# A change to a kernel

A Trainium2 kernel in raw Bass. Each change is traced through the code before it is run; then its result is given, and at the end why.

## The inputs

From the reference program:

~~~python
D_MODEL = 1024
BATCH = 1
SEQ = 1024
DEPTH = 1
N_MIXERS = 2
N_HYENA_LAYERS = (DEPTH + N_MIXERS - 1) // N_MIXERS
N_NA_LAYERS = DEPTH // N_MIXERS
GRID_W = 64
RMS_EPS = 1e-6
HY_SHORT_CONV = 3
HY_EMB_DIM = 33
HY_N_BANDS = (HY_EMB_DIM - 1) // 2
HY_FILTER_WIDTH = 64
HY_FAST_DECAY_PCT = 0.3
HY_SLOW_DECAY_PCT = 1.5
HY_DECAY_TARGET = 1e-2
NA_HEADS = 16
NA_HEAD_DIM = D_MODEL // NA_HEADS
NA_KH = 8
NA_KW = 16
FFN_HIDDEN = -(-8 * D_MODEL // (3 * 256)) * 256
CTX_LEN = 256
GLA_HEADS = 4
GLA_DK = 128
GLA_DV = 256
GLA_KW = GLA_HEADS * GLA_DK
GLA_VW = GLA_HEADS * GLA_DV
GATE_RANK = 16
GATE_NORM = 16.0
CHUNK = 64
ROPE_BASE = 10000.0
POOL_WINDOWS = (2, 4, 8, 16)
POOL_GROUPS = 4
POOL_W = D_MODEL
POOL_GW = POOL_W // POOL_GROUPS
EPS = 1e-6
IN_SPLITS = (GLA_KW, GLA_KW, GLA_VW, GLA_VW, GATE_RANK, GATE_RANK, POOL_W, POOL_W, D_MODEL, D_MODEL)
D_IN = 2 * GLA_KW + 2 * GLA_VW + 2 * GATE_RANK + 2 * POOL_W + 2 * D_MODEL
_drawn_inputs = setup_inputs
def setup_inputs(seed=0):
    out = dict(first_inputs(seed))
    for name, value in second_inputs(seed + 1).items():
        if name != "x":
            out[name + "_2"] = value
    return out
def setup_inputs(seed=0):
    import zlib
    import numpy as np
    out = dict(_drawn_inputs(seed))
    spreads = {}
    factors = {'norm_mix': 2.866,
     'norm_ffn': 10.955,
     'norm_final': 7.892,
     'hy_b_in': 3.208,
     'hy_conv_b': 3.071,
     'hy_f_b1': 8.0,
     'hy_f_b2': 8.0,
     'hy_f_b3': 8.0,
     'hy_f_freq': 8.0,
     'hy_decay': 3.054,
     'b_mod_2': 4.713,
     'hy_b_out': 8.0,
     'ctx_2': 3.375,
     'gla_norm_g_2': 5.334,
     'pool_scale_2': 5.01}
    for name, (base, spread) in spreads.items():
        noise = np.random.default_rng([zlib.crc32(name.encode()), seed]).standard_normal(out[name].shape)
        drawn = base * np.exp(spread * noise) if base else spread * noise
        out[name] = __import__('jax').numpy.asarray(drawn.astype(out[name].dtype))
    for name, factor in factors.items():
        out[name] = (out[name] * factor).astype(out[name].dtype)
    return out
~~~

## The kernel

This version passes the check below. Parts that the changes do not touch are left out, as marked.

~~~python
from contextlib import ExitStack
import numpy as np
import concourse.bass as bass
from concourse import mybir
F32 = mybir.dt.float32
F32R = mybir.dt.float32r
ACT = mybir.ActivationFunctionType
ALU = mybir.AluOpType
ds = bass.ds
P = 128
D = 1024
T = 1024
KT = D // P
TC = 256
# ... lines 15 to 21 stand in the diff
NCH = T // CH
NCC = TC // CH
GATE_NORM = 16.0
CLAMP = 40.0 * GATE_NORM
# ... lines 26 to 29 left out
PAD = 8
# ... lines 31 to 57 left out
def inv_rows(e):
    return max(o for o, j in enumerate(INV) if j[0] == "rows" and j[1] <= 128 * e < j[1] + j[2])
PAIRS = N2 // 2
# ... lines 61 to 67 left out
def sfwd_aux(*job):
    return len([j for j in SFWD[:SFWD.index(job)] if j[0] != "panel"]) + 1
# ... lines 70 to 77 left out
def ztap_aux(*job):
    return len([j for j in ZTAP[:ZTAP.index(job)] if j[0] != "panel"]) + 1
PHASES = [("mlp0", 1, 0), ("zin0", 1, 1), ("zin1", 1, 1), ("norm1", 1, 0), ("zin2", 1, 1), ("mlp1", 1, 0),
          ("zin3", 1, 1), ("mlp2", 1, 0), ("ztap", len(ZTAP), len(ZPANELS)), ("sfwd", len(SFWD), X0_SFWD),
          ("spec", 0, 0), ("inv", len(INV), 0), ("wout", 8, 8), ("first", 1, 1), ("norm2", 1, 0), ("second", 3, 3)]
for _f in range(2, S_END + 1):
# ... lines 84 to 92 stand in the diff
    if _f % 2 == 0:
        RING += [("d", _f - 2, _i) for _i in range(4)]
def item(kind, j, i=0):
    return RING.index((kind, j, i))
Q_JUMP = item("f", S_END - 1)
# ... lines 98 to 101 left out
for _j in range(0, S_END, 2):
# ... lines 103 to 105 left out
PHASES += [("norm3s", 1, 0), ("lrx", 1, 0), ("norm3", 1, 0), ("lr", 1, 1), ("heads", HJ * HEADS, HP * HEADS), ("mixa", 8, 8),
# ... lines 107 to 110 left out
TS = T // 2
J0, N0, A0 = {}, {}, {}
_j = _n_ = 0
for _name, _jobs, _pan in PHASES:
# ... lines 115 to 120 left out
RING_PANELS = N0[f"f{S_END}"] - N0[f"f{S_FIRST}"]
assert N0[f"f{S_FIRST}"] % 2 == 0 and QSLOT[-1] == 3
assert N0["wout"] % 2 == 0
assert V_PANEL % 2 == 0 and HP % 2 == 0
_a = 0
AUX = {"norm1": 1, "mlp0": 1, "mlp1": 1, "mlp2": 1, "ztap": 2 * N2, "sfwd": len(SFWD) - X0_SFWD, "inv": len(INV), "norm2": 1,
       "norm3s": 1, "normc": 1, "lrx": 1, "heads": HA * HEADS, "pool": 8, "norm4": 1, "norm5": 1}
# ... lines 128 to 136 left out
    def wait(self, but=0):
        self.eng.wait_ge(self.sem, self.base + (self.n - but))
    def link(self, ins):
        self.do(ins)
        self.wait()
# ... lines 142 to 146 left out
def program(nc, d, out):
    ctx = ExitStack()
    with ctx:
# ... lines 150 to 152 left out
        def sem(name):
            return ctx.enter_context(nc.semaphore(name))
# ... lines 155 to 161 left out
        RA = RH + 65536
        RX = RA + 65536
        RT = RX + 32768
        assert o_small + 568 <= o_raw and RT + 18880 <= nc.sbuf_usable_end
        K = 1024
# ... lines 167 to 179 left out
        H = at("H", [P, 2, KT, T], RH, F32R)
# ... lines 181 to 190 left out
        crep = at("crep", [P, 2 * D], RA + 56 * K)
# ... lines 192 to 194 left out
        Hf = H[:, :, :, :].bitcast(F32)
        T2h = at("T2h", [P, 2, 4, TS], RA, F32R)
        T2t = at("T2t", [P, 2, 4, TS], RA)
        T3h = at("T3h", [P, 2, 4, TS], RA + 32 * K, F32R)
        T3t = at("T3t", [P, 2, 4, TS], RA + 32 * K)
        T4h = [at("T4hi", [P, 4, TS], RA + 24 * K, F32R), at("T4lo", [P, 4, TS], RA + 56 * K, F32R)]
        T4t = at("T4t", [P, 4, TS], RA + 56 * K)
        S1w, S2w = (at(f"S{x + 1}w", [P, 4, P], RT + 4 * K + 2 * K * x) for x in range(2))
# ... lines 203 to 212 left out
        S = at("S", [P, KT, T], RA)
# ... lines 214 to 231 left out
        CX = at("CX", [P, KT, TC], RA + 56 * K)
        cxacc = at("cxacc", [P, TC], RA + 31 * K)
# ... lines 234 to 254 left out
        OE, SZA, SGA = [KD[0], KD[1]], BB, ROT
        SS = [at("SF", [P, DV], RT + 16 * K), at("SB", [P, DV], RT + 17 * K)]
# ... lines 257 to 259 left out
        W_U = T + 2 * PAD
# ... lines 261 to 283 left out
        panel_done, aux_done = sem("panel_done"), sem("aux_done")
        evac = [sem(f"evac{s}") for s in range(4)]
        act_chain, dve_chain = sem("act_chain"), sem("dve_chain")
# ... lines 287 to 310 left out
        class NormSems:
            def __init__(self, tag, chain=True, split=True, tiles=True):
# ... lines 313 to 317 left out
                if split:
                    self.hi, self.lo = sem(f"hi_{tag}"), sem(f"lo_{tag}")
        n1, n2 = NormSems("mix", tiles=False), NormSems("ffn", tiles=False)
        n3, ncx, n4 = NormSems("x2"), NormSems("ctx"), NormSems("fin2", split=False)
# ... lines 322 to 328 left out
        silu_c = sem("silu_c")
        mod_in = [sem(f"mod_in{m}") for m in range(2)]
        crep_in = vec_in
        mod_used = sem("mod_used")
# ... lines 333 to 349 left out
        skip_made, y_made, y_hi, y_lo = sem("skip_made"), sem("y_made"), sem("y_hi"), sem("y_lo")
        xr_in = sem("xr_in")
        gx_hi, gx_lo, gx0 = n2.hi, n2.lo, KT
# ... lines 353 to 355 left out
        sg_made, ff_prod, ff_hi, ff_lo = (sem(x) for x in ("sg_made", "ff_prod", "ff_hi", "ff_lo"))
        q_hi, q_lo, q_done, q_sum = (arg_made, 3), (tabs_made, N2), (decay_made, N2), (hb_made, 1)
        v1_made, u_made, d_out = (tap_sum, N2), (c_made, 24), (s_made, KT)
        t_sum, t_hi, t_lo = (skip_made, KT), (y_made, KT), (sn_made, PAIRS)
        t1_sum, t1_lo = (y_hi, KT), (y_lo, KT)
        gate_part, silu_part = (n1.sq, KT), (n1.acc, KT + 2)
# ... lines 362 to 367 stand in the diff
            kind, j, i = RING[m]
            if kind == "d":
                return quarter(wraw, i)
            return {0: quarter(wraw, 0), 2: quarter(wraw, 3), 5: quarter(wraw, 1)}[i]
        def panel_of(kind, j):
            return N0[f"{kind}{j}"]
        def raw_landed(n):
            return raw_in[n % 2], 16 * (n // 2 + 1)
        def d_done(j, o):
            if ("d", j, 0) in RING:
                return past(q_done, item("d", j, o // 2) + 1) if o % 2 else past(d_out, D_OUTS[j] + o // 2 + 1)
# ... lines 379 to 381 left out
        def a_tile(f):
            return 4 + f % 2 if f < S_END else f - S_END
        def gate_panel(f):
            return ("first", 0) if f == 0 else ("second", 1) if f == 1 else (f"f{f}", 0)
        def up_panel(f):
            return ("second", 0) if f == 0 else ("second", 2) if f == 1 else (f"f{f}", 1)
        x_spilled, rot_in, cx_in = sem("x_spilled"), sem("rot_in"), sem("cx_in")
# ... lines 389 to 424 left out
        def heads_pe(pe, h, free, panel_mm, first=False):
# ... lines 426 to 585 left out
        def heads_act(act, h, ch, first=False, last=False):
# ... lines 587 to 616 left out
            act.wait_ge(hi_made if first else split_made, h * HP + V_PANEL)
# ... lines 618 to 661 left out
            for e in range(2):
                act.wait_ge(panel_done, h * HP + (N0["heads"] + 5 + e))
                A_(SZA[e][:, :], p(21 + e)[:, :], ACT.Silu).then_inc(evac[slot("heads", 21 + e)], 1)
# ... lines 665 to 697 left out
        def heads_dve(dve, h, ch, first=False, last=False):
# ... lines 699 to 836 left out
            if last:
                for q in range(2):
# ... lines 839 to 841 left out
                    V_.tensor_tensor(A[:, 1, O_ORDER[q], :], TT[q][:, :], A[:, 0, O_ORDER[q], :].bitcast(F32),
                                     ALU.subtract).then_inc(za_lo, 1)
# ... lines 844 to 858 left out
        def _(sp):
# ... lines 860 to 867 left out
            for k in range(2):
                sp.dma_start(X[:, k, :], xv[:, k, :]).then_inc((cx_in, x_in[0])[k], 16)
# ... lines 870 to 882 left out
            def modp(f):
                if f >= 2:
                    sp.wait_ge(mod_used, f - 1)
                sp.dma_start((mw if f < 16 else TT[2:4])[f % 2][:, :], d["modp"][f, :, :]).then_inc(mod_in[f % 2], 16)
            def conditions(crep=crep):
                sp.dma_start(crep[:, :], d["cvec"].to_broadcast([P, 2 * D])).then_inc(crep_in, 16)
            panels(2, 4)
            sp.wait_ge(n1.lo, KT)
# ... lines 891 to 941 left out
            for m in range(N2):
# ... lines 943 to 949 left out
                if m == 11:
# ... lines 951 to 956 left out
                    sp.wait_ge(split_made, N0["wout"])
# ... lines 958 to 967 left out
            sp.wait_ge(panel_done, N0["wout"])
# ... lines 969 to 975 left out
            n = N0["wout"]
# ... lines 977 to 979 left out
            panel(n + 1, (n + 1) % 2)
            sp.wait_ge(ended["pe"], 1)
            sp.wait_ge(ended["act"], 1)
# ... lines 983 to 992 stand in the diff
                for m in fs:
                    if m + 2 < 16:
                        loads.setdefault(N0[f"f{f}"] + 3 + (m - fs[0]) // 2, []).append(m + 2)
            def ff_panel(n):
                name = [x for x, _, k in PHASES if k and N0[x] <= n][-1]
                q = n - N0[name]
                if name == "down2":
# ... lines 1000 to 1007 left out
                    f = int(name[1:])
                    panel(n, n % 2, down_rows[f // 8] - 2 * FPARTS[f // 8] + 2 * (f % 8) + q)
            def split_panels(lo, hi):
# ... lines 1011 to 1025 stand in the diff
            for f in range(S_FIRST, S_END):
                n = N0[f"f{f}"] + 2
                ring_panel(n + 1, "f", f, 2)
                ring_panel(n, "f", f, 5)
                if f % 2 == 0:
# ... lines 1031 to 1038 stand in the diff
            n = N0["lr"]
            for q in range(2):
                sp.wait_ge(split_made, n + q - 1)
                panel(n + q, (n + q) % 2)
# ... lines 1043 to 1102 left out
        def _(pool):
# ... lines 1104 to 1109 left out
            def pair(i, quick=False):
                for s in range(2):
# ... lines 1112 to 1117 left out
                    nc.gpsimd.tensor_tensor(wlo[:, s, :, :], wraw[:, s, :, :], whi[:, s, :, :].bitcast(F32),
                                            ALU.subtract).then_inc(split_made, 1)
            def rest(pairs_lo, pairs_hi):
                with pool.Fori(pairs_lo, pairs_hi) as i:
                    pair(i)
            rest(1, N0["wout"] // 2)
# ... lines 1124 to 1133 left out
            sub, add = ALU.subtract, ALU.add
            tt = nc.gpsimd.tensor_tensor
            def split(n):
                s = n % 2
                pool.wait_ge(*raw_landed(n))
                pool.wait_ge(panel_done, n - 1)
                nc.gpsimd.tensor_copy(whi[:, s, :, :], wraw[:, s, :, :]).then_inc(hi_made, 1)
                pool.wait_ge(hi_made, n + 1)
                tt(wlo[:, s, :, :], wraw[:, s, :, :], whi[:, s, :, :].bitcast(F32), sub).then_inc(split_made, 1)
            n_sum = 0
            def sum_(out, a, b, op):
                nonlocal n_sum
                tt(out, a, b, op).then_inc(t_sum[0], 1)
                n_sum += 1
                return n_sum
            def summed(n):
                pool.wait_ge(*past(t_sum, n))
            def moving_sums(k):
                sum_(T3t[:, 1, k, :], Hf[:, 0, k, TS:T], Hf[:, 1, k, TS:T], add)
                n = sum_(T3t[:, 0, k, :], Hf[:, 0, k + 4, TS:T], Hf[:, 1, k + 4, TS:T], add)
# ... lines 1154 to 1161 stand in the diff
                summed(n)
                return sum_(T4t[:, k, :], T4t[:, k, :], T2t[:, 1, k, :], sub)
# ... lines 1164 to 1170 stand in the diff
                n = sum_(Ht[:, 1, k, TS:T], Hf[:, 0, k, TS:T], Hf[:, 1, k, TS:T], add)
                summed(n)
                n = sum_(Ht[:, 0, k, TS:T], Hf[:, 0, k, 0:TS], Hf[:, 1, k, 0:TS], add)
                summed(n)
                return sum_(Ht[:, 1, k, TS:T], Ht[:, 1, k, TS:T], Ht[:, 0, k, TS:T], sub)
            def first_low(k):
                pool.wait_ge(*past(t_hi, 12 + k + 1))
                tt(H[:, 1, k, TS:T], Ht[:, 1, k, TS:T], Hf[:, 0, k, TS:T], sub).then_inc(t_lo[0], 1)
            def weight_sums(f):
                n, q = panel_of("f", f), 4 * (f - S_FIRST)
                pool.wait_ge(*raw_landed(n + 1))
                if f > S_FIRST:
                    pool.wait_ge(*past(q_lo, item("f", f - 1, 6) + 1))
                tt(S1w[:, :, :], quarter(wraw, 2), quarter(wraw, 3), add).then_inc(q_sum[0], 1)
                pool.wait_ge(*raw_landed(n))
                pool.wait_ge(*past(q_sum, q + 1))
                tt(S2w[:, :, :], S1w[:, :, :], quarter(wraw, 0), sub).then_inc(q_sum[0], 1)
                tt(S3w[:, :, :], quarter(wraw, 0), quarter(wraw, 2), sub).then_inc(q_sum[0], 1)
            def low(m, src):
# ... lines 1190 to 1200 stand in the diff
                low(m + 3, S1w[:, :, :])
                pool.wait_ge(*past(q_sum, q + 3))
                low(m + 4, S3w[:, :, :])
                low(m + 5, raw_quarter(m + 5))
# ... lines 1205 to 1237 stand in the diff
                if f % 2 == 0:
                    m = item("d", f - 2)
                    for i in range(4):
                        low(m + i, raw_quarter(m + i))
            pool.sem_inc(hi_made, RING_PANELS)
            pool.sem_inc(split_made, RING_PANELS)
            n = N0[f"f{S_END}"]
            pool.wait_ge(*past(q_done, item("f", S_END - 1, 3) + 1))
            for k in range(4):
                pool.dma_start(H[:, :, k, TS:T], b12[:, :, k, :]).then_inc(b12_back[0], 16)
            for u in range(2):
                pool.wait_ge(*raw_landed(n + u))
# ... lines 1250 to 1253 left out
            rest(N0[f"d{S_END - 2}"] // 2, N0["lr"] // 2)
            split(N0["lr"])
            pool.wait_ge(n3.acc, KT + 1)
            split(N0["heads"])
            n = N0["heads"] + 1
            pool.wait_ge(*raw_landed(n))
# ... lines 1260 to 1263 left out
            split(n + 1)
# ... lines 1265 to 1267 left out
            rest(V_PANEL // 2 + HEADS * HP // 2, NSPLIT // 2)
# ... lines 1269 to 1277 left out
        def _(pe):
# ... lines 1279 to 1283 left out
            def panel_mm(p, ws, act, width, nk, ready=None, order=range(KT), part=range(KT), pair=(whi, wlo)):
                last = None
                step = min(512, width)
                for q, k in enumerate(order[:nk]):
                    if q not in part:
                        continue
                    if ready is not None:
                        pe.wait_ge(ready[0], ready[1] + q + 1)
# ... lines 1292 to 1297 left out
            def panel_jobs(phase, trips, act, nk=8, ready=None, per=4, order=range(KT)):
                n0 = N0[phase]
                with pe.Fori(0, trips) as i:
                    for u in range(per):
                        pe.wait_ge(split_made, i * per + (n0 + u + 1))
                        free(phase, u, i, per)
                        panel_mm(ps[slot(phase, u)], (n0 + u) % 2, act, T, nk, ready, order).then_inc(panel_done, 1)
# ... lines 1305 to 1325 left out
            def mlp(phase, u, w, src, ready):
                free(phase, u)
                pe.wait_ge(*ready)
# ... lines 1329 to 1521 left out
            def hidden(f):
                ph = f"f{f}"
                for u in range(2):
                    n = N0[ph] + u
                    pe.wait_ge(split_made, n + 1)
                    free(ph, u)
                    p = ps[slot(ph, u)]
                    if f == S_END and u == 0:
                        for c, ks in ((0, range(KT)), (1, (4, 5, 6, 7, 0, 1, 2, 3))):
                            for q, k in enumerate(ks):
                                if c and k == 0:
                                    pe.wait_ge(*past(b12_back, 64))
                                for w, a in ((whi, 0), (whi, 1), (wlo, 0)):
                                    last = mm(p[:, c * TS:(c + 1) * TS], w[:, n % 2, k, :], H[:, a, k, c * TS:(c + 1) * TS],
                                              start=(q == 0 and w is whi and a == 0), stop=(q == KT - 1 and w is wlo))
                    else:
                        last = panel_mm(p, n % 2, H, T, 8)
                    last.then_inc(panel_done, 1)
            def down(j):
                ph, ring = f"d{j}", ("d", j, 0) in RING
                for o in range(KT):
                    if ring:
                        m = item("d", j, o // 2)
# ... lines 1545 to 1553 left out
                    for k in range(2):
                        if o == 0:
                            pe.wait_ge(ff_lo, j + k + 1)
                        for w, a in ((whi, 0), (whi, 1), (wlo, 0)):
                            for c in range(2):
                                last = mm(ps[slot(ph, o)][:, c * TS:(c + 1) * TS], w[:, ws, c0 + k, :],
                                          A[:, a, 4 + k, c * TS:(c + 1) * TS],
                                          start=(k == 0 and w is whi and a == 0), stop=(k == 1 and w is wlo))
                    last.then_inc(d_done(j, o)[0], 1)
            def seven(f):
                ph, m0, q = f"f{f}", item("f", f), f - S_FIRST
# ... lines 1565 to 1570 left out
                            last = mm(bank, w[:, s // 2, 4 * (s % 2) + k, :], moving(r, k),
                                      start=(k == 0 and w is whi and r == 0), stop=(k == 3 and w is wlo))
                    last.then_inc(q_done[0], 1)
                free(ph, 0)
# ... lines 1575 to 1586 stand in the diff
                pe.wait_ge(*past(v1_made, q + 1))
                product(5, a[:, 0:TS], lambda r, k: H[:, r, k + 4, 0:TS])
                pe.wait_ge(*past(u_made, 2 * q + 2))
                product(6, a[:, TS:T], lambda r, k: H[:, r, k + 4, TS:T])
            for f in range(2, S_END + 1):
                if S_FIRST <= f < S_END:
                    seven(f)
                else:
# ... lines 1595 to 1604 stand in the diff
            pe.wait_ge(split_made, N0["lr"] + 1)
            free("lrx", 0)
            ws = N0["lr"] % 2
# ... lines 1608 to 1635 left out
            pe.wait_ge(ncx.lo, KT)
# ... lines 1637 to 1703 left out
        def _(act):
            A_ = nc.scalar.activation
            ch = Steps(act, act_chain)
            def square(n, src, k, ring=TT):
                act.wait_ge(n.acc, k + 1)
                A_(ring[k % 2][:, :], src, ACT.Square).then_inc(n.sq, 1)
# ... lines 1710 to 1713 left out
            def norm_hi(n, hi, shift, ring=TT):
                for k in range(KT):
                    act.wait_ge(n.h, k + 1)
                    A_(hi(k), ring[k % 2][:, :], ACT.Identity, bias=shift(k)).then_inc(n.hi, 1)
            def h_hi(k):
                return H[:, 0, k, :]
            def gained_hi(n, src, dst, gain):
                A_(dst, src, ACT.Copy, scale=gain).then_inc(n.hi, 1)
            act.wait_ge(vec_in, 16)
            ch.link(A_(fbf[:, :], vec[:, VEC["f_b1"]:VEC["f_b1"] + 3], ACT.Copy, scale=vcol("f_freq")))
            for k in range(KT):
                act.wait_ge(x_in[k // 2] if k else cx_in, 16)
# ... lines 1726 to 1869 left out
            def residual_squares(ph, n, src, gain=None):
                with act.Fori(0, 2) as i:
                    for u in range(4):
                        e = i * 4 + u
                        x = src[:, ds(e, 1), :].rearrange("p a t -> p (a t)")
# ... lines 1875 to 1881 left out
            residual_squares("wout", n2, X, "norm_ffn")
            rsqrt(n2)
            act.wait_ge(n2.rb, 1)
            A_(TT[3][:, :], ps[slot("norm2", 0)][:, :], ACT.Copy).then_inc(evac[slot("norm2", 0)], 1)
            def ff_silu(f):
                ph, u = gate_panel(f)
                act.wait_ge(evac[slot(ph, u)], turn(ph, u) + 1)
                A_(TT[0][:, :], TT[0][:, :], ACT.Silu).then_inc(sg_made, 1)
            def ff_high(f):
                if 2 <= f < S_END:
                    act.wait_ge(*d_done(f - 2 - f % 2, KT - 1))
                elif a_tile(f) >= 4 and f > 1:
# ... lines 1894 to 1903 stand in the diff
                A_(H[:, 0, k, TS:T], Ht[:, 1, k, TS:T], ACT.Copy).then_inc(t_hi[0], 1)
            def high(m):
                kind, j, i = RING[m]
                n = panel_of(kind, j)
                if kind == "d":
                    act.wait_ge(*raw_landed(n + i // 2))
                    src = raw_quarter(m)
                elif i in (0, 2, 5):
                    act.wait_ge(*raw_landed(n + (i == 2)))
                    src = raw_quarter(m)
                else:
                    act.wait_ge(*past(q_sum, 4 * (j - S_FIRST) + {1: 2, 3: 1, 4: 3, 6: 4}[i]))
                    src = {1: S2w, 3: S1w, 4: S3w, 6: S2w}[i][:, :, :]
                if QPREV[m] is None:
                    act.wait_ge(panel_done, N0[f"d{S_FIRST - 3}"] + QSLOT[m] // 2 + 1)
                else:
                    act.wait_ge(*past(q_done, QPREV[m] + 1))
                A_(quarter(whi, QSLOT[m]), src, ACT.Copy).then_inc(q_hi[0], 1)
            def highs(lo, hi):
                for m in range(lo, min(hi, len(RING))):
                    high(m)
            def seven_act(f):
                m, q, ph = item("f", f), f - S_FIRST, f"f{f}"
# ... lines 1927 to 1929 left out
                A_(TT[0][:, 0:TS], ps[slot(ph, 0)][:, 0:TS], ACT.Copy).then_inc(v1_made[0], 1)
                highs(m + 5, m + 10)
                act.wait_ge(*past(gate_part, 2 * q + 1))
                A_(TT[0][:, 0:TS], TT[0][:, 0:TS], ACT.Silu).then_inc(silu_part[0], 1)
# ... lines 1934 to 1959 stand in the diff
                seven_act(f)
                if f % 2 == 0:
                    m = item("d", f - 2)
                    highs(m + 4, m + 8)
# ... lines 1964 to 1980 stand in the diff
                    e = i * 4 + u
                    act.wait_ge(evac[slot("down2", u)], turn("down2", u, i, 4) + 1)
                    act.wait_ge(nf1.acc, e + 1)
# ... lines 1984 to 1997 left out
            def hx_hi(k):
                act.wait_ge(n3.h, k + 1)
                A_(H[:, 0, k, :], BB[k % 2][:, :], ACT.Identity, bias=mod[:, k, 0:1]).then_inc(n3.hi, 1)
# ... lines 2001 to 2015 left out
            act.wait_ge(n3.lo, KT - 1)
# ... lines 2017 to 2025 left out
            for q, t in enumerate(O_ORDER):
# ... lines 2027 to 2030 left out
                if t >= KT - 2:
                    src = OE[t % 2]
                else:
                    src = TT[q % 4 if q < 4 else q - 6]
# ... lines 2035 to 2037 left out
                A_(A[:, 0, t, :], src[:, :], ACT.Copy).then_inc(za_hi, 1)
# ... lines 2039 to 2051 left out
            for g in range(4):
# ... lines 2053 to 2060 left out
                for m in range(2):
                    s = slot("pool", 6 * g + 2 + m)
                    act.wait_ge(panel_done, N0["pool"] + 4 * g + 2 + m + 1)
                    A_(TT[m][:, :], ps[s][:, :], ACT.Silu).then_inc(evac[s], 1)
# ... lines 2065 to 2067 left out
            act.wait_ge(crep_in, 48)
            A_(crep2[:, :], crep2[:, :], ACT.Silu).then_inc(silu_c, 1)
            for e in range(KT):
                act.wait_ge(panel_done, N0["gb"] + e + 1)
                if e == KT - 1:
                    act.wait_ge(mod_used, 24)
# ... lines 2074 to 2081 left out
            act.wait_ge(mod_used, 24)
# ... lines 2083 to 2122 left out
        def _(dve):
# ... lines 2124 to 2128 left out
            def add_square(n, k, acc, tile, tiles=2):
                dve.wait_ge(n.sq, k + 1)
                V_.tensor_tensor(acc, acc, tile, ALU.add).then_inc(n.acc, 1)
                dve.wait_ge(n.acc, k + (tiles + 1))
# ... lines 2133 to 2145 left out
            def norm_tiles(n, phase, src, gain, hi=None, lo=None, shift=None, ring=TT, width=T):
                r = ps[slot(phase, 0)][:, 0:width]
                def low(k):
                    dve.wait_ge(n.hi, k + 1)
                    V_.scalar_tensor_tensor(out=lo(k), in0=ring[k % 2][:, :], scalar=shift(k), in1=hi(k).bitcast(F32),
                                            op0=ALU.add, op1=ALU.subtract).then_inc(n.lo, 1)
                dve.wait_ge(n.rb, 1)
                for k in range(KT):
                    if k >= 2 and hi is not None:
                        dve.wait_ge(n.lo, k - 1)
# ... lines 2156 to 2182 left out
            def gained_lo(n, e, src, lo, hi, gain):
                dve.wait_ge(n.hi, e + 1)
                V_.scalar_tensor_tensor(out=lo, in0=src, scalar=gain, in1=hi.bitcast(F32), op0=ALU.mult, op1=ALU.subtract
                                        ).then_inc(n.lo, 1)
# ... lines 2187 to 2309 left out
            def y_lo_of(e):
                dve.wait_ge(y_hi, e + 1)
                V_.tensor_tensor(A[:, 1, e, :], TT[2 + e % 2][:, :], A[:, 0, e, :].bitcast(F32), ALU.subtract
                                 ).then_inc(y_lo, 1)
            for e in range(KT):
                o = INV.index(("tile", e))
# ... lines 2316 to 2330 left out
            sum_start(n2, TT[2][:, :])
            dve.wait_ge(xr_in, 16)
            with dve.Fori(0, 2) as i:
                for u in range(4):
                    e = i * 4 + u
                    dve.wait_ge(panel_done, e + (N0["wout"] + 1))
                    x = X[:, ds(e, 1), :].rearrange("p a t -> p (a t)")
                    V_.scalar_tensor_tensor(out=x, in0=ps[slot("wout", u)][:, :], scalar=vcol("b_out", e), in1=x,
                                            op0=ALU.add, op1=ALU.add).then_inc(evac[slot("wout", u)], 1)
                    dve.wait_ge(evac[slot("wout", u)], turn("wout", u, i, 4) + 1)
                    gained_lo(n2, e, x, H[:, 1, ds(e, 1), :].rearrange("p a t -> p (a t)"),
# ... lines 2342 to 2347 stand in the diff
                gs, us = slot(ga, gu), slot(ua, uu)
                dve.wait_ge(panel_done, N0[ga] + gu + 1)
                V_.tensor_tensor(TT[0][:, :], ps[gs][:, :], TT[3][:, :], ALU.mult).then_inc(evac[gs], 1)
                dve.wait_ge(panel_done, N0[ua] + uu + 1)
                V_.tensor_tensor(TT[2][:, :], ps[us][:, :], TT[3][:, :], ALU.mult).then_inc(evac[us], 1)
                dve.wait_ge(evac[us], turn(ua, uu) + 1)
                dve.wait_ge(sg_made, f + 1)
                V_.tensor_tensor(TT[2][:, :], TT[2][:, :], TT[0][:, :], ALU.mult).then_inc(ff_prod, 1)
            def ff_low(f):
                dve.wait_ge(ff_hi, f + 1)
                V_.tensor_tensor(A[:, 1, a_tile(f), :], TT[2][:, :], A[:, 0, a_tile(f), :].bitcast(F32),
                                 ALU.subtract).then_inc(ff_lo, 1)
                dve.wait_ge(ff_lo, f + 1)
            def d_evac(j, o):
                ph = f"d{j}"
                dve.wait_ge(*d_done(j, o))
                V_.tensor_tensor(X[:, o, :], ps[slot(ph, o)][:, :], X[:, o, :], ALU.add).then_inc(evac[slot(ph, o)], 1)
            def seven_dve(f):
                ph, m, q = f"f{f}", item("f", f), f - S_FIRST
                sa_, sb_ = slot(ph, 0), slot(ph, 1)
                a, b = ps[sa_], ps[sb_]
                ca_, cb2 = slice(0, TS), slice(TS, T)
# ... lines 2370 to 2372 left out
                if f % 2 == 0:
                    ff_low(f - 1)
# ... lines 2375 to 2394 left out
            def first_sum(k):
                ch.link(V_.tensor_tensor(Ht[:, 1, k, TS:T], Hf[:, 0, k, TS:T], Hf[:, 1, k, TS:T], ALU.add))
                ch.link(V_.tensor_tensor(Ht[:, 0, k, TS:T], Hf[:, 0, k, 0:TS], Hf[:, 1, k, 0:TS], ALU.add))
                V_.tensor_tensor(Ht[:, 1, k, TS:T], Ht[:, 1, k, TS:T], Ht[:, 0, k, TS:T], ALU.subtract
                                 ).then_inc(t1_sum[0], 1)
            def first_low(k):
# ... lines 2401 to 2409 stand in the diff
                    i_ = V_.tensor_tensor_reduce(mprod[:, :], mw[f % 2][:, :], crep[:, w * D:(w + 1) * D], 1.0, 0.0,
                                                 ALU.mult, ALU.add, macc[:, f % 8, w:w + 1])
                    if w:
                        i_.then_inc(mod_used, 1)
                        dve.wait_ge(mod_used, f + 1)
                    else:
                        ch.link(i_)
                if f % 8 == 7:
# ... lines 2418 to 2427 stand in the diff
                        d_evac(f - 2, o)
                        if f == S_FIRST - 1:
                            if o == 0:
# ... lines 2431 to 2438 left out
                ff_low(f)
            for f in range(S_FIRST, S_END):
                seven_dve(f)
                if f % 2 == 0:
                    for o in range(KT):
                        d_evac(f - 2, o)
# ... lines 2445 to 2452 stand in the diff
                                     ALU.mult))
# ... lines 2454 to 2469 stand in the diff
            sum_start(nf1, TT[2][:, :], 1)
            sum_start(n3, TT[3][:, :], 1)
            def down_out(e):
                dve.wait_ge(panel_done, N0["down2"] + e + 1)
                V_.tensor_tensor(X[:, e, :], ps[slot("down2", e)][:, :], X[:, e, :], ALU.add
                                 ).then_inc(evac[slot("down2", e)], 1)
                dve.wait_ge(evac[slot("down2", e)], turn("down2", e) + 1)
            def gx_low(e):
                dve.wait_ge(gx_hi, gx0 + e + 1)
                V_.scalar_tensor_tensor(out=H[:, 1, e, :], in0=X[:, e, :], scalar=gfm[:, e:e + 1],
                                        in1=H[:, 0, e, :].bitcast(F32), op0=ALU.mult, op1=ALU.subtract
                                        ).then_inc(gx_lo, 1)
            def squares_added(e):
                add_square(nf1, e, TT[2][:, :], TT[0][:, :], 1)
                add_square(n3, e, TT[3][:, :], TT[1][:, :], 1)
# ... lines 2485 to 2501 left out
            def hx(k):
                if k >= 2:
                    dve.wait_ge(n3.lo, k - 1)
                V_.scalar_tensor_tensor(out=BB[k % 2][:, :], in0=X[:, k, :], scalar=gfm[:, k:k + 1],
                                        in1=R3[:, :], op0=ALU.mult, op1=ALU.mult).then_inc(n3.h, 1)
            def hx_lo(k):
                dve.wait_ge(n3.hi, k + 1)
                V_.scalar_tensor_tensor(out=H[:, 1, k, :], in0=BB[k % 2][:, :], scalar=mod[:, k, 0:1],
                                        in1=H[:, 0, k, :].bitcast(F32), op0=ALU.add, op1=ALU.subtract).then_inc(n3.lo, 1)
# ... lines 2511 to 2535 left out
            for q, t in enumerate(O_ORDER):
# ... lines 2537 to 2540 left out
                src = OE[t % 2] if t >= KT - 2 else TT[q % 4 if q < 4 else q - 6]
                dve.wait_ge(za_hi, q + 1)
                V_.tensor_tensor(A[:, 1, t, :], src[:, :], A[:, 0, t, :].bitcast(F32), ALU.subtract).then_inc(za_lo, 1)
# ... lines 2544 to 2558 left out
            for g, w in enumerate(POOL_WINDOWS):
                dve.wait_ge(pool_in, 32 * (g + 1))
                for u in range(2):
                    s = slot("pool", 6 * g + u)
                    dve.wait_ge(evac[s], turn("pool", 6 * g + u) + 1)
                    src, span, width, q = up[u], 1, W_U, 0
                    while span < w:
# ... lines 2566 to 2568 left out
                        src, span, q = dst, span * 2, q + 1
                    lo = PAD - w // 2
                    ch.link(V_.tensor_tensor(pd[u][:, :], src[:, lo:lo + T], icnt[:, :], ALU.mult))
                    V_.tensor_tensor(pd[u][:, :], pd[u][:, :], up[u][:, PAD:PAD + T], ALU.subtract).then_inc(pd_made, 1)
                    dve.wait_ge(pd_made, 2 * g + u + 1)
                for m in range(2):
# ... lines 2575 to 2580 left out
                    V_.tensor_tensor(A[:, 1, 2 * g + m, :], TT[2 + m][:, :], A[:, 0, 2 * g + m, :].bitcast(F32),
                                     ALU.subtract).then_inc(pb_lo, 1)
                    dve.wait_ge(pb_lo, 2 * g + m + 1)
            dve.wait_ge(silu_c, 2)
# ... lines 2585 to 2646 left out
def _constants():
# ... lines 2648 to 2663 left out
    r, n2 = np.arange(P)[:, None], np.arange(N2)[None, :]
# ... lines 2665 to 2698 left out
    for g, wd in enumerate(POOL_WINDOWS):
        lo = np.clip(tt - wd // 2, 0, T - 1)
        hi = np.clip(tt + (wd - 1 - wd // 2), 0, T - 1)
        icnt[g] = 1.0 / (hi - lo + 1)
    f4 = lambda x: np.ascontiguousarray(x, np.float32)
    return {"cst": cst, "feat": f4(feat), "kfft": f4(kf.reshape(GROUPS, P, 5 * P)), "cos": f4(cos), "sin": f4(sin),
            "icnt": f4(icnt)}
def _layout(x):
# ... lines 2707 to 2732 left out
    def add(w, f, rows=slice(None)):
# ... lines 2734 to 2751 left out
    low = np.zeros((D, 48), np.float32)
# ... lines 2753 to 2755 left out
    for h in range(HEADS):
        add(wi2[:, q_:k_], h)
        add(wi2[:, k_:v_], h)
        first = (N0["heads"] + 2) % 2
# ... lines 2760 to 2774 left out
    modp = np.ascontiguousarray(g["w_mod_2"][0].T).reshape(24, P, D)
# ... lines 2776 to 2794 left out
~~~

## The check

Each version is built for the chip and then run in the instruction-level simulator with its race detector on. The run must end, and the outputs must be finite and agree with the reference within bounds. A version can fail by a data race, a semaphore race, a deadlock, NaN or inf, wrong values, a read of memory that it has not written, or a refusal by the build. The simulator fills memory that was never written with NaN and refuses most reads of bytes that still belong to an earlier tile.

## Change 1, to the kernel above

~~~diff
--- before.py
+++ after.py
@@ -15,7 +15,7 @@
 F = 2816
 FPARTS = (8, 8, 6)
 FTILES = F // P
-S_FIRST, S_END = 9, 16
+S_FIRST, S_END = 3, 16
 EPS = 1e-6
 HEADS, DK, DV = 4, 128, 256
 CH = 128
@@ -84,9 +84,9 @@
     PHASES += [(f"f{_f}", 2, 2)]
     if _f % 2 == 0:
         PHASES += [(f"d{_f - 2}", 8, 2)]
-PHASES += [("f17", 2, 2), ("normc", 1, 0)] + [(f"f{_f}", 2, 2) for _f in range(18, FTILES)]
-PHASES += [("normcb", 1, 0), ("down2", 8, 8)]
-MOD_AT = {_f: range(4 * (_f - 2), 4 * (_f - 1)) for _f in range(2, 6)}
+PHASES += [(f"f{_f}", 2, 2) for _f in range(S_END + 1, FTILES - 1)]
+PHASES += [("normc", 1, 0), (f"f{FTILES - 1}", 2, 2), ("normcb", 1, 0), ("down2", 8, 8)]
+MOD_AT = {_f: range(4 * (_f - S_END), 4 * (_f - S_END) + 4) for _f in range(S_END, S_END + 4)}
 RING = []
 for _f in range(S_FIRST, S_END):
     RING += [("f", _f, _i) for _i in range(7)]
@@ -362,6 +362,7 @@
         b12_moved, b12_back = feat_in, (y_late, 16 * len(Y_HALVES))
         def past(sem_base, n):
             return sem_base[0], sem_base[1] + n
+        T_ORDER = (0, 2, 3, 1)
         def quarter(w, s):
             return w[:, s // 2, 4 * (s % 2):4 * (s % 2) + 4, :]
         def raw_quarter(m):
@@ -983,10 +984,6 @@
             sp.wait_ge(ended["dve"], 1)
             sp.dma_start(X[:, :, :], xv).then_inc(xr_in, 16)
             panels(N0["wout"] + 2, N0["second"] + 1)
-            sp.wait_ge(panel_done, N0["wout"] + 8)
-            conditions()
-            modp(0)
-            modp(1)
             down_rows = [N0["first"] + 16, N0["first"] + 40, N0["first"] + 60]
             loads = {}
             for f, fs in MOD_AT.items():
@@ -1011,15 +1008,18 @@
                 for n in range(lo, hi):
                     for f in loads.get(n, ()):
                         modp(f)
+                    if n == N0["f20"] + 1:
+                        sp.wait_ge(mod_used, 16)
+                        sp.wait_ge(cx_in, 16)
+                        sp.dma_start(CX[:, :, :], d["ctxT"].rearrange("(k p) t -> p k t", p=P)).then_inc(cx_in, 16)
                     sp.wait_ge(split_made, n - 1)
                     ff_panel(n)
             panels(N0["second"] + 1, N0["second"] + 3)
-            split_panels(N0["f2"], N0["f4"])
             sp.wait_ge(n2.lo, KT)
             for a in range(2):
                 sp.dma_start(b12[:, a, :, :], Hf[:, a, 0:4, TS:T]).then_inc(b12_moved, 16)
             n = N0[f"f{S_FIRST}"]
-            split_panels(N0["f4"], n + 2)
+            split_panels(N0["f2"], n + 2)
             def ring_panel(n, kind, j, i):
                 sp.wait_ge(*past(q_lo, item(kind, j, i) + 1))
                 ff_panel(n)
@@ -1031,8 +1031,9 @@
                     ring_panel(n + 2, "d", f - 2, 1)
                     ring_panel(n + 3, "d", f - 2, 3)
             sp.wait_ge(*past(q_done, len(RING)))
-            sp.wait_ge(cx_in, 16)
-            sp.dma_start(CX[:, :, :], d["ctxT"].rearrange("(k p) t -> p k t", p=P)).then_inc(cx_in, 16)
+            conditions()
+            modp(0)
+            modp(1)
             split_panels(N0[f"f{S_END}"] + 2, N0["lr"])
             sp.wait_ge(aux_done, A0["ztap"] + 2 * N2)
             sp.dma_start(wup_h[:, :], d["wup"][:, 0:DK]).then_inc(wup_in, 16)
@@ -1154,8 +1155,6 @@
                 sum_(T2t[:, 1, k, :], Hf[:, 0, k, 0:TS], Hf[:, 1, k, 0:TS], add)
                 summed(n)
                 n = sum_(T3t[:, 1, k, :], T3t[:, 0, k, :], T3t[:, 1, k, :], sub)
-                if k == 0:
-                    pool.wait_ge(mod_used, 16)
                 sum_(T4t[:, k, :], Hf[:, 0, k + 4, 0:TS], Hf[:, 1, k + 4, 0:TS], add)
                 summed(n)
                 n = sum_(T2t[:, 1, k, :], T2t[:, 1, k, :], T3t[:, 1, k, :], add)
@@ -1164,7 +1163,7 @@
             def moving_low(k):
                 for q, (lo, hi) in enumerate(((T3h[:, 1, k, :], T3h[:, 0, k, :]), (T2h[:, 1, k, :], T2h[:, 0, k, :]),
                                               (T4h[1][:, k, :], T4h[0][:, k, :]))):
-                    pool.wait_ge(*past(t_hi, 3 * k + q + 1))
+                    pool.wait_ge(*past(t_hi, 3 * T_ORDER.index(k) + q + 1))
                     src = (T3t[:, 1, k, :], T2t[:, 1, k, :], T4t[:, k, :])[q]
                     tt(lo, src, hi.bitcast(F32), sub).then_inc(t_lo[0], 1)
             def first_sums(k):
@@ -1190,11 +1189,12 @@
                 pool.wait_ge(*past(q_hi, m + 1))
                 s = QSLOT[m]
                 tt(quarter(wlo, s), src, quarter(whi, s).bitcast(F32), sub).then_inc(q_lo[0], 1)
-            def weight_quarters(f):
+            def weight_quarters(f, made=0):
                 m, q = item("f", f), 4 * (f - S_FIRST)
-                low(m, raw_quarter(m))
-                pool.wait_ge(*past(q_sum, q + 2))
-                low(m + 1, S2w[:, :, :])
+                if not made:
+                    low(m, raw_quarter(m))
+                    pool.wait_ge(*past(q_sum, q + 2))
+                    low(m + 1, S2w[:, :, :])
                 pool.wait_ge(*past(q_lo, m + 2))
                 tt(S2w[:, :, :], quarter(wraw, 1), S2w[:, :, :], sub).then_inc(q_sum[0], 1)
                 low(m + 2, raw_quarter(m + 2))
@@ -1205,33 +1205,31 @@
                 pool.wait_ge(*past(q_sum, q + 4))
                 low(m + 6, S2w[:, :, :])
             s0 = S_FIRST
-            rest(N0["wout"] // 2, N0[f"f{s0 - 3}"] // 2)
-            for u in range(2):
-                split(N0[f"f{s0 - 3}"] + u)
-            moving_sums(0)
-            split(N0[f"d{s0 - 5}"])
-            moving_low(0)
-            split(N0[f"d{s0 - 5}"] + 1)
-            moving_sums(1)
-            split(N0[f"f{s0 - 2}"])
-            moving_low(1)
-            split(N0[f"f{s0 - 2}"] + 1)
+            n = N0["first"]
+            rest(N0["wout"] // 2, (n + 2) // 2)
+            split(n + 2)
+            pool.wait_ge(n2.lo, KT)
             moving_sums(2)
-            split(N0[f"f{s0 - 1}"])
+            split(n + 3)
+            moving_sums(3)
+            split(n + 4)
             moving_low(2)
-            split(N0[f"f{s0 - 1}"] + 1)
-            moving_sums(3)
-            split(N0[f"d{s0 - 3}"])
             moving_low(3)
-            split(N0[f"d{s0 - 3}"] + 1)
+            for u in range(5, 8):
+                split(n + u)
             pool.wait_ge(panel_done, N0[f"f{s0 - 1}"] + 2)
             pool.wait_ge(b12_moved, 64)
             for k in range(2):
                 first_sums(k)
+            n, m = N0[f"f{s0}"], item("f", s0)
+            pool.wait_ge(*raw_landed(n))
+            low(m, raw_quarter(m))
             weight_sums(s0)
+            pool.wait_ge(*past(q_sum, 2))
+            low(m + 1, S2w[:, :, :])
             for k in range(2):
                 first_low(k)
-            weight_quarters(s0)
+            weight_quarters(s0, 2)
             for f in range(s0 + 1, S_END):
                 weight_sums(f)
                 weight_quarters(f)
@@ -1575,12 +1573,13 @@
                 product(0, a[:, 0:TS], lambda r, k: H[:, r, k, 0:TS])
                 free(ph, 1)
                 if q == 0:
-                    pe.wait_ge(*past(t_lo, 12))
+                    pe.wait_ge(*past(t_lo, 6))
+                    pe.wait_ge(*past(t1_lo, 6))
                 product(1, b[:, TS:T], lambda r, k: T2h[:, r, k, :])
                 product(2, b[:, 0:TS], lambda r, k: T4h[r][:, k, :])
                 if q == 0:
-                    pe.wait_ge(*past(t_lo, 14))
-                    pe.wait_ge(*past(t1_lo, 2))
+                    pe.wait_ge(*past(t_lo, 8))
+                    pe.wait_ge(*past(t1_lo, 8))
                 product(3, a[:, TS:T], lambda r, k: H[:, r, k, TS:T])
                 pe.wait_ge(*past(u_made, 2 * q + 1))
                 product(4, b[:, TS:T], lambda r, k: T3h[:, r, k, :])
@@ -1595,10 +1594,10 @@
                     hidden(f)
                 if f % 2 == 0:
                     down(f - 2)
-            hidden(17)
+            for f in range(S_END + 1, FTILES - 1):
+                hidden(f)
             norm_sums("normc", (cxacc, ncx, KT + 2), width=TC)
-            for f in range(18, FTILES):
-                hidden(f)
+            hidden(FTILES - 1)
             free("normcb", 0)
             norm_spread("normcb", ncx, cr, TC)
             panel_jobs("down2", 2, A, nk=FTILES - S_END, ready=(ff_lo, S_END))
@@ -1894,10 +1893,10 @@
                     act.wait_ge(*d_done(S_END - 2, KT - 1))
                 act.wait_ge(ff_prod, f + 1)
                 A_(A[:, 0, a_tile(f), :], TT[2][:, :], ACT.Copy).then_inc(ff_hi, 1)
-            def moving_high(k):
+            def moving_high(k, ready):
+                act.wait_ge(*ready)
                 for q, (hi, src) in enumerate(((T3h[:, 0, k, :], T3t[:, 1, k, :]), (T2h[:, 0, k, :], T2t[:, 1, k, :]),
                                                (T4h[0][:, k, :], T4t[:, k, :]))):
-                    act.wait_ge(*past(t_sum, 7 * k + 7))
                     A_(hi, src, ACT.Copy).then_inc(t_hi[0], 1)
             def first_high(k, ready):
                 act.wait_ge(*ready)
@@ -1934,26 +1933,20 @@
                 highs(m + 10, m + 11)
                 act.wait_ge(*past(gate_part, 2 * q + 2))
                 A_(TT[0][:, TS:T], TT[0][:, TS:T], ACT.Silu).then_inc(sg_made, 1)
-            for f in range(2):
-                ff_silu(f)
-                ff_high(f)
-            act.wait_ge(crep_in, 32)
-            A_(crep[:, :], crep[:, :], ACT.Silu).then_inc(silu_c, 1)
-            for f in range(2, S_FIRST - 1):
-                ff_silu(f)
-                if f == S_FIRST - 3:
-                    moving_high(0)
-                    moving_high(1)
-                if f == S_FIRST - 2:
-                    moving_high(2)
-                ff_high(f)
-            ff_silu(S_FIRST - 1)
-            moving_high(3)
+            moving_high(0, past(t1_sum, 1))
+            moving_high(2, past(t_sum, 7))
+            ff_silu(0)
+            ff_high(0)
+            moving_high(3, past(t_sum, 14))
+            moving_high(1, past(t1_sum, 2))
+            ff_silu(1)
+            ff_high(1)
+            ff_silu(2)
             high(0)
-            first_high(0, past(t_sum, 28 + 3))
-            first_high(1, past(t_sum, 28 + 6))
-            first_high(2, past(t1_sum, 1))
-            first_high(3, past(t1_sum, 2))
+            first_high(0, past(t_sum, 14 + 3))
+            first_high(1, past(t_sum, 14 + 6))
+            first_high(2, past(t1_sum, 3))
+            first_high(3, past(t1_sum, 4))
             ff_high(S_FIRST - 1)
             highs(1, 4)
             for f in range(S_FIRST, S_END):
@@ -1964,17 +1957,19 @@
                     ff_high(f)
                 else:
                     ff_high(f)
-            ff_silu(S_END)
-            ff_high(S_END)
+            act.wait_ge(crep_in, 32)
+            A_(crep[:, :], crep[:, :], ACT.Silu).then_inc(silu_c, 1)
+            for f in range(S_END, FTILES - 2):
+                ff_silu(f)
+                ff_high(f)
             act.wait_ge(cx_in, 32)
             for k in range(KT):
                 square(ncx, CX[:, k, :], k, SS)
-            ff_silu(17)
-            ff_high(17)
+            ff_silu(FTILES - 2)
+            ff_high(FTILES - 2)
             rsqrt(ncx, 2, cv, cr)
-            for f in range(18, FTILES):
-                ff_silu(f)
-                ff_high(f)
+            ff_silu(FTILES - 1)
+            ff_high(FTILES - 1)
             norm_hi(ncx, lambda k: HC[0][:, k, :], lambda k: mod[:, k, 1:2], SS)
             with act.Fori(0, 2) as i:
                 for u in range(4):
@@ -2342,6 +2337,16 @@
                               H[:, 0, ds(e, 1), :].rearrange("p a t -> p (a t)"), vcol("norm_ffn", e))
                     add_square(n2, e, TT[2][:, :], TT[u % 2][:, :])
             norm_rstd(n2, "norm2", nv[:, 0:8], nr[:, 0:8], nq[:, 0:8])
+            def moving_sums(k):
+                ch.link(V_.tensor_tensor(T3t[:, 1, k, :], Hf[:, 0, k, TS:T], Hf[:, 1, k, TS:T], ALU.add))
+                ch.link(V_.tensor_tensor(T3t[:, 0, k, :], Hf[:, 0, k + 4, TS:T], Hf[:, 1, k + 4, TS:T], ALU.add))
+                ch.link(V_.tensor_tensor(T2t[:, 1, k, :], Hf[:, 0, k, 0:TS], Hf[:, 1, k, 0:TS], ALU.add))
+                ch.link(V_.tensor_tensor(T3t[:, 1, k, :], T3t[:, 0, k, :], T3t[:, 1, k, :], ALU.subtract))
+                ch.link(V_.tensor_tensor(T4t[:, k, :], Hf[:, 0, k + 4, 0:TS], Hf[:, 1, k + 4, 0:TS], ALU.add))
+                ch.link(V_.tensor_tensor(T2t[:, 1, k, :], T2t[:, 1, k, :], T3t[:, 1, k, :], ALU.add))
+                V_.tensor_tensor(T4t[:, k, :], T4t[:, k, :], T2t[:, 1, k, :], ALU.subtract).then_inc(t1_sum[0], 1)
+            dve.wait_ge(n2.lo, KT)
+            moving_sums(0)
             dve.wait_ge(evac[slot("norm2", 0)], turn("norm2", 0) + 1)
             def ff_product(f):
                 (ga, gu), (ua, uu) = gate_panel(f), up_panel(f)
@@ -2401,9 +2406,19 @@
                 dve.wait_ge(*past(t_hi, 12 + k + 1))
                 V_.tensor_tensor(H[:, 1, k, TS:T], Ht[:, 1, k, TS:T], Hf[:, 0, k, TS:T], ALU.subtract
                                  ).then_inc(t1_lo[0], 1)
-            for f in range(2):
-                ff_product(f)
-                ff_low(f)
+            def moving_low(k):
+                for q, (lo, src, hi) in enumerate(((T3h[:, 1, k, :], T3t[:, 1, k, :], T3h[:, 0, k, :]),
+                                                   (T2h[:, 1, k, :], T2t[:, 1, k, :], T2h[:, 0, k, :]),
+                                                   (T4h[1][:, k, :], T4t[:, k, :], T4h[0][:, k, :]))):
+                    dve.wait_ge(*past(t_hi, 3 * T_ORDER.index(k) + q + 1))
+                    V_.tensor_tensor(lo, src, hi.bitcast(F32), ALU.subtract).then_inc(t1_lo[0], 1)
+            ff_product(0)
+            moving_low(0)
+            ff_low(0)
+            moving_sums(1)
+            ff_product(1)
+            moving_low(1)
+            ff_low(1)
             def modulation(f, mw=mw, crep=crep, mprod=mprod):
                 dve.wait_ge(mod_in[f % 2], 16 * (f // 2 + 1))
                 for w in range(2):
@@ -2418,10 +2433,7 @@
                     ch.link(V_.tensor_tensor(mod[:, f - 7:f + 1, :], macc[:, :, :],
                                              vec[:, VEC["b_mod"] + f - 7:VEC["b_mod"] + f + 1].unsqueeze(2)
                                              .to_broadcast([P, 8, 2]), ALU.add))
-            dve.wait_ge(silu_c, 1)
             for f in range(2, S_FIRST):
-                for m in MOD_AT.get(f, ()):
-                    modulation(m)
                 ff_product(f)
                 if f % 2 == 0:
                     for o in range(KT):
@@ -2445,8 +2457,15 @@
                     ff_low(f)
             dve.sem_inc(panel_done, RING_PANELS)
             ff_low(S_END - 1)
-            ff_product(S_END)
-            ff_low(S_END)
+            dve.wait_ge(silu_c, 1)
+            for f in range(S_END, FTILES - 2):
+                for m in MOD_AT[f]:
+                    modulation(m)
+                ff_product(f)
+                ff_low(f)
+                if f == S_END:
+                    for o in range(KT):
+                        d_evac(S_END - 2, o)
             ch.link(V_.tensor_scalar(mgs[:, :, :], mod[:, 8:16, :], 1.0, None, ALU.add))
             ch.link(V_.tensor_tensor(mgs[:, :, :], mgs[:, :, :],
                                      vec[:, VEC["norm2"]:VEC["norm2"] + 8].unsqueeze(2).to_broadcast([P, 8, 2]),
@@ -2454,16 +2473,14 @@
             ch.link(V_.tensor_tensor(gfm[:, :], mgs[:, :, 0], vec[:, VEC["norm_final"]:VEC["norm_final"] + 8],
                                      ALU.mult))
             sum_start(ncx, cxacc[:, :])
-            for o in range(KT):
-                d_evac(S_END - 2, o)
-                add_square(ncx, o, cxacc[:, :], SS[o % 2][:, :])
-            ff_product(17)
-            ff_low(17)
+            for k in range(KT):
+                add_square(ncx, k, cxacc[:, :], SS[k % 2][:, :])
+            ff_product(FTILES - 2)
+            ff_low(FTILES - 2)
             norm_rstd(ncx, "normc", cv[:, :], cr[:, :], cq[:, :])
             dve.sem_inc(evac[slot("normc", 0)], 1)
-            for f in range(18, FTILES):
-                ff_product(f)
-                ff_low(f)
+            ff_product(FTILES - 1)
+            ff_low(FTILES - 1)
             norm_tiles(ncx, "normcb", lambda k: CX[:, k, :], lambda k: mgs[:, k, 1:2],
                        lambda k: HC[0][:, k, :], lambda k: HC[1][:, k, :], lambda k: mod[:, k, 1:2], SS, TC)
             dve.wait_ge(ncx.h, KT)
~~~

### Trace

**Step 1. The hunks in order.**
- `S_FIRST` goes from 9 to 3, so ring phases f3..f15 use seven products.
- PHASES: f17..f20, normc, f21, normcb. `MOD_AT` now has keys 16..19 with four modulations each.
- `T_ORDER = (0, 2, 3, 1)`.
- SP: `conditions()`, `modp(0)` and `modp(1)` move behind `q_done`. The CX load moves to panel f20+1, and the b12 spill precedes f2's panels.
- Pool: the `mod_used` wait leaves `moving_sums`. Pool makes k = 2, 3 only, `low(m)` and `low(m+1)` come earlier, and `weight_quarters(s0, 2)` skips them.
- PE: seven's counts become `t_lo` 6/8 and `t1_lo` 6/8. normc follows f20.
- ACT: moving highs run in order 0, 2, 3, 1. The crep Silu comes after the ring, and the CX squares after f19.
- DVE: sums and lows for k = 0, 1 are new. Modulation sits in f16..f19, d14's evacuation after f16, and the ncx sums after f19.

**Step 2. Memory of the moving operands.** With K = 1024, T2 covers RA to RA+16K, T3 covers RA+32K to +48K, T4hi RA+24K to +32K, and T4lo/T4t RA+56K to +64K. `crep` (2·1024·4 = 8K) and `CX` (8·256·4 = 8K) are both at RA+56K. By these offsets A's tiles 4 and 5 would be 16..24K and 48..56K, if A starts at RA with 4K per tile; its declaration is left out. So f0 and f1 (`a_tile` 4, 5) miss T2, T3 and T4.

Could a moving sum overwrite A while wout still reads it? Pool and DVE both run `wait_ge(n2.lo, KT)`. `gained_lo(7)` follows `dve.wait_ge(panel_done, e + (N0["wout"] + 1))`, so all eight wout jobs are complete by then.

**Step 3. Was the dropped `mod_used` 16 wait needed for T4t?** It kept T4t off a live `crep`. Now `conditions()` follows `sp.wait_ge(*past(q_done, len(RING)))`, where f15's product 6 is finished, and product 2 was the last reader of T4lo. The Silu waits for `crep_in` 32 (16 from vec, 16 from here). The hazard has reversed direction and is ordered.

**Step 4. Counts of the shared sums.** Pool: `moving_sums(2)` makes `t_sum` 7, `moving_sums(3)` 14, and `first_sums` for k = 0, 1 make 17 and 20. ACT waits for 7, 14, 14+3 and 14+6. DVE: `t1_sum` becomes 1 and 2 from moving sums, 3 and 4 from first sums. ACT waits for 1, 2, 3, 4.

`t_hi`: the order 0, 2, 3, 1 gives k=0 counts 1..3, k=2 4..6, k=3 7..9, k=1 10..12. `T_ORDER.index(k)` returns 0, 3, 1, 2 for k = 0, 1, 2, 3, which agrees. The first highs stay at 12+k+1.

`t_lo`: Pool makes 3+3 = 6, then 8. `t1_lo`: DVE makes 6, then 8 with `first_low` for k = 2, 3. PE waits for exactly these, and each semaphore has one incrementing engine in this window, so intermediate values have a single meaning.

**Step 5. New DVE `moving_sums` hazards.** T3t[:,1], T3t[:,0], T2t, the difference, T4t and the T2t sum are each linked with `ch.link`, which waits. The T4t result increments `t1_sum`. The Trainium skill warns that the drain does not protect same-engine read-after-write; these waits do. ACT then writes T3h[:,0,k], the scratch half, after its last reader. In `moving_low` the low overwrites its own source elementwise after the corresponding `t_hi`, so ACT has already read it. Operands are SBUF fp32 with equal shapes [128,512], legal on DVE.

**Step 6. Do the engines wait in a circle at the start?** Let n = N0["first"]. Pool's `rest` ends at n+1; `split(n+2)` needs `panel_done` n+1, which job "first" gives. Then sums(2). ACT: high(0) on `t1_sum` 1, high(2) on `t_sum` 7, then `ff_silu(0)`. DVE: sums(0), then `ff_product(0)`, whose PSUM evacuations precede its `sg_made` wait. `split(n+3)` needs panel n+1, second's job 0, then sums(3), and ACT reaches high(3). DVE's `ff_low(0)` needs `ff_high(0)`, which stands before high(3). DVE sums(1) then frees high(1), so `ff_silu(1)` follows. No cycle.

Pool's later splits n+4..n+7 cover f2 and d0 (n+4..5, n+6..7), and f3 starts at the even n+8.

**Step 7. Entry to the ring.** ACT `high(0)` waits for d0's first panel. Down(0) needs `ff_lo` 1 and 2, made before. Pool's `low(m)` waits for `q_hi` 1, and its first_sums already ran, so first_high(0, 1) pass. `high(1)` needs `q_sum` 2, which `weight_sums(3)` makes before Pool waits in `low(m+1)`. `ff_high(2)` needs d0 complete, with DVE evacuating after `ff_product(2)`. Pool's overwrite of H's second half waits for f2's two panels and `b12_moved` 64. The DVE lines placing first_sum and first_low in this loop are left out. QSLOT, QPREV and D_OUTS are also left out; the ring grows from 61 to 115 items, which cannot be checked further here.

**Step 8. `weight_quarters(3, 2)`.** The skipped `low(m)` and `low(m+1)` were issued earlier, giving `q_lo` 1 and 2, and the function waits for `q_lo` m+2 before overwriting S2w. ACT's read of S2w is covered by `q_hi` 2 inside `low(m+1)`. Nothing is counted twice.

**Step 9. Modulation loads, taking f16's first panel as 0.** d14 has panels 2, 3; f17 4, 5; f18 6, 7; f19 8, 9; f20 10, 11; f21 12, 13. Loads: m 2,3 at panel 3; 4,5 at 4; 6,7 at 7; 8,9 at 8; 10,11 at 9; 12,13 at 10; 14,15 at 11.

First trip: DVE waits in modulation(2) before `ff_product(16)`. SP reaches panel 3 after split panel 0, and `modp(2)` needs `mod_used` 1, already made.

Middle trip: modulation(8) before `ff_product(18)` needs SP at panel 8, so `split_made` 6 at the preceding step, hence panel 5 split and d14's panel 3 done. That needs d14 evacuated. The added `if f == S_END` evacuation runs before f17's modulations, so this passes.

Last trip: `modp(14)` needs `mod_used` 13, `modp(15)` 14, then SP waits for 16. Panels through 10 are already requested and DVE at f19 has panels 6, 7 behind it, so it delivers 16. CX then replaces `crep`, all of whose modulation reads precede `mod_used` 16.

**Step 10. Tail.** Tiles 0..3 for f16..f19 reuse T2/T3; `ff_product(16)` observes PE after seven(15). f20 and f21 use tiles 4 and 5, guarded by `d_done(S_END - 2, KT - 1)`. `cxacc` at RA+31K lies in dead T4hi. ACT squares, DVE add_square, PE hidden(20) then normc, and f21 come in the same order on all three, and PHASES matches. `mod[:, 8:16]` is complete after modulation 15, before `mgs`. The addresses of `mw`, `mprod` and `macc` are left out; their first use now waits for every ring product, but a DVE scratch overlap in f15 cannot be excluded from print.

**Step 11. Weighing.** No printed line yields a fault. The riskiest new access is the `crep` and then `CX` DMA over T4lo, closed by `past(q_done, len(RING))` and `mod_used` 16. Residual risk lies in the unseen slot tables, where a deadlock or race could hide, and in the unseen `mw` address. The forecast is a pass.

Verdict before the run: it passes the check (chance of passing: 77 in 100).

### Result

The version failed with a data race.

~~~text
RaceCondition: Single-core race (core 0)
WRITE(Ht_80) without proper synchronization with prior op READ(H_63) which is DVE instruction #309, but this WRITE is only synchronized with DVE instructions through #304.
Prior Instruction I-15797 : DVE TensorTensor wait:S[ff_lo]>=1 out=[dt.float32@T3t_84_set+2560:[[4096, 128], [1, 512]]] in=[dt.float32@H_63_set+1536:[[16384, 128], [1, 512]], dt.float32@H_63_set+9728:[[16384, 128], [1, 512]]] op=AluOpType.add  update:S[dve_chain]++1
Current Instruction I-1184 :  PL TensorTensor out=[dt.float32@Ht_80_set+9728:[[16384, 128], [1, 512]]] in=[dt.float32@H_63_set+1536:[[16384, 128], [1, 512]], dt.float32@H_63_set+9728:[[16384, 128], [1, 512]]] op=AluOpType.add  update:S[skip_made]++1
~~~

## Trying a fix

Pool's write on `Ht` at +9728 (8192 + 1024 + 512, so `Ht[:, 1, 1, TS:T]`) is the first sum of `first_sums(1)`. DVE #309 is the first sum of the new DVE `moving_sums(1)`, reading H at +1536 and +9728. Counting back, #308 is `ff_low(0)`, #305 to #307 `moving_low(0)`, #304 the last product of `ff_product(0)`. Pool knows #304 through `moving_low(3)`: its `t_hi` counts follow `ff_high(0)`. Its waits for f2's panels and `b12_moved` order PE and the spill, not #309. Moving k = 0, 1 to DVE set this off; Pool formerly made those sums itself. Pool must wait for `t1_sum` 2 before overwriting. The mirror case is ordered: DVE's `moving_low(1)` waits for `t_hi` 12, behind ACT's wait for `t_sum` 14.

~~~diff
--- before.py
+++ after.py
@@ -1220,4 +1220,5 @@
             pool.wait_ge(panel_done, N0[f"f{s0 - 1}"] + 2)
             pool.wait_ge(b12_moved, 64)
+            pool.wait_ge(*past(t1_sum, 2))
             for k in range(2):
                 first_sums(k)
~~~

`t1_sum` 2 is the last instruction of `moving_sums(1)`, whose earlier ones are linked, so both k = 0 and k = 1 reads are done. DVE reaches it after `ff_low(0)`, which needs only `t_sum` 7 and early panels that Pool has already supplied: no circle. Increments 3 and 4 follow the counted ones on DVE. The main risk is a second fault hidden behind this one, in the left-out slot tables or scratch addresses. Chance of passing: 77 in 100.

The patched version passed the check.

The run confirms that no further fault hid behind the race in the simulator; the patched version was not run on a chip. The patch cures the fault and keeps the whole change. It orders slightly more than the fault needs: `first_sums(0)` now waits for `moving_sums(1)` too. The DVE calls of `first_sum`, which make increments 3 and 4, stand in left-out lines. The forecast's "needs only `t_sum` 7 and early panels" holds only for what Pool supplies: `ff_low(0)` also waits for `ff_hi` 1, which ACT makes behind `t1_sum` 1 and `sg_made`'s Silu. Neither of these depends on the new wait, so there is still no circle.

## Why change 1 failed

The rule is in the Trainium skill's architecture page: engines run in parallel and only semaphores order them. Before the change, Pool made all the moving sums itself, ahead of `first_sums` and with `summed` waits, so its own order and waits protected the reads for k = 0, 1. A chip has the same gap; wrong sums there depend on timing (not run).

The trace in hindsight. Step 7 went wrong. It says "Pool's overwrite of H's second half waits for f2's two panels and `b12_moved` 64" and closes there, although the change had added DVE as another reader of that half: `V_.tensor_tensor(T3t[:, 1, k, :], Hf[:, 0, k, TS:T], Hf[:, 1, k, TS:T], ALU.add)`.

Step 5 visited that line but checked its chain, its outputs and the legality of its operands. It did not ask who later overwrites the inputs. Step 4 counted `t1_sum` 1 and 2 for ACT and did not ask whether Pool's overwrite comes after them. Through ACT's `t_hi` it comes after 1, but nothing puts it after 2.

The printed code showed it: Pool runs `first_sums` for `range(2)`, and even its `t_hi` waits ahead of them stop at 9, while k = 1 supplies 10 to 12 under `T_ORDER`. Step 11's "No printed line yields a fault" is therefore false. The ring sizes 61 and 115 recount correctly.

To carry over. When a change moves reads of a buffer from the engine that later overwrites it to another engine, check that a wait, or a chain of waits through other engines, orders the overwrite after the new reader's last read. The old engine's own order and waits no longer cover it, and waits for other readers need not either.
